# Query/key normalisation read straight from PSUM, with shorter Newton steps in the two attention norms

A Trainium2 kernel in Tile, reviewed for correctness before it was run.

## The reference

~~~python
import math
import jax, jax.numpy as jnp
from jax import lax
import numpy as np
D_MODEL = 1024
BATCH = 1
SEQ = 512
DEPTH = 2
N_MIXERS = 2
N_A_LAYERS = (DEPTH + N_MIXERS - 1) // N_MIXERS
N_B_LAYERS = DEPTH // N_MIXERS
A_HEADS = D_MODEL // 128
A_DHEAD = D_MODEL // (2 * A_HEADS)
A_VDIM = 2 * A_DHEAD
Q_BLOCK = 128
R_HEADS = max(4, D_MODEL // 256)
R_DK = D_MODEL // R_HEADS
R_DV = 2 * R_DK
CHUNK = 128
D_FF = 4 * D_MODEL
PLE_DIM = 256
EPS = 1e-6
kernel_name = "hybrid_diffattn_retnet_sqrelu_ple"
def rms_norm(x, g):
    xf = x.astype(jnp.float32)
    y = xf * lax.rsqrt(jnp.mean(xf * xf, axis=-1, keepdims=True) + EPS)
    return (y * g.astype(jnp.float32)).astype(x.dtype)
def alibi_slopes(n):
    return jnp.array([2.0 ** (-8.0 * (h + 1) / n) for h in range(n)], dtype=jnp.float32)
def diff_attention(xn, w_qkv, w_o, g_q, g_k, lam_q1, lam_k1, lam_q2, lam_k2, g_sub, lambda_init):
    B, S, _ = xn.shape
    qkv = xn @ w_qkv
    q = qkv[..., :D_MODEL].reshape(B, S, A_HEADS, 2, A_DHEAD)
    k = qkv[..., D_MODEL:2 * D_MODEL].reshape(B, S, A_HEADS, 2, A_DHEAD)
    v = qkv[..., 2 * D_MODEL:].reshape(B, S, A_HEADS, A_VDIM)
    q = rms_norm(q, g_q) * (A_DHEAD ** -0.5)
    k = rms_norm(k, g_k)
    lam = (jnp.exp(jnp.sum(lam_q1.astype(jnp.float32) * lam_k1.astype(jnp.float32)))
           - jnp.exp(jnp.sum(lam_q2.astype(jnp.float32) * lam_k2.astype(jnp.float32)))
           + lambda_init)
    slopes = alibi_slopes(A_HEADS)
    nb = S // Q_BLOCK
    q_blocks = q.reshape(B, nb, Q_BLOCK, A_HEADS, 2, A_DHEAD).transpose(1, 0, 2, 3, 4, 5)
    key_pos = jnp.arange(S)
    def one_block(args):
        qb, bi = args
        q_pos = bi * Q_BLOCK + jnp.arange(Q_BLOCK)
        s = jnp.einsum('bqhcd,bkhcd->bhcqk', qb, k).astype(jnp.float32)
        dist = q_pos[:, None] - key_pos[None, :]
        bias = -slopes[:, None, None] * dist.astype(jnp.float32)
        s = s + bias[None, :, None]
        s = jnp.where(dist[None, None, None] >= 0, s, -jnp.inf)
        a = jax.nn.softmax(s, axis=-1)
        attn = a[:, :, 0] - lam * a[:, :, 1]
        return jnp.einsum('bhqk,bkhe->bqhe', attn.astype(v.dtype), v)
    o = lax.map(one_block, (q_blocks, jnp.arange(nb)))
    o = o.transpose(1, 0, 2, 3, 4).reshape(B, S, A_HEADS, A_VDIM)
    o = rms_norm(o, g_sub) * (1.0 - lambda_init)
    return o.reshape(B, S, A_HEADS * A_VDIM) @ w_o
def retention(xn, w_in, w_out, g_gn):
    B, S, _ = xn.shape
    dt = xn.dtype
    proj = xn @ w_in
    qw, kw, vw = R_HEADS * R_DK, R_HEADS * R_DK, R_HEADS * R_DV
    q = proj[..., :qw]
    k = proj[..., qw:qw + kw] * (R_DK ** -0.5)
    v = proj[..., qw + kw:qw + kw + vw]
    gate = proj[..., qw + kw + vw:]
    N = S // CHUNK
    qc = q.reshape(B, N, CHUNK, R_HEADS, R_DK)
    kc = k.reshape(B, N, CHUNK, R_HEADS, R_DK)
    vc = v.reshape(B, N, CHUNK, R_HEADS, R_DV)
    gamma = 1.0 - 2.0 ** (-5.0 - jnp.arange(R_HEADS, dtype=jnp.float32))
    log_g = jnp.log(gamma)
    pos = jnp.arange(CHUNK, dtype=jnp.float32)
    diff = pos[:, None] - pos[None, :]
    intra_decay = jnp.where(diff[None] >= 0,
                            jnp.exp(jnp.maximum(diff, 0.0)[None] * log_g[:, None, None]),
                            0.0).astype(dt)
    q_dec = jnp.exp((pos[:, None] + 1.0) * log_g[None, :]).astype(dt)
    k_dec = jnp.exp((CHUNK - 1.0 - pos[:, None]) * log_g[None, :]).astype(dt)
    chunk_dec = jnp.exp(CHUNK * log_g).astype(dt)
    sc = jnp.einsum('bnihd,bnjhd->bnhij', qc, kc) * intra_decay[None, None]
    intra = jnp.einsum('bnhij,bnjhe->bnihe', sc, vc)
    def step(R, xs):
        q_n, k_n, v_n = xs
        cross = jnp.einsum('bihd,bhde->bihe', q_n, R) * q_dec[None, :, :, None]
        R_new = (chunk_dec[None, :, None, None] * R
                 + jnp.einsum('bjhd,bjhe->bhde', k_n * k_dec[None, :, :, None], v_n))
        return R_new, cross
    R0 = jnp.zeros((B, R_HEADS, R_DK, R_DV), dtype=dt)
    _, cross = lax.scan(step, R0, (qc.transpose(1, 0, 2, 3, 4),
                                   kc.transpose(1, 0, 2, 3, 4),
                                   vc.transpose(1, 0, 2, 3, 4)))
    o = intra + cross.transpose(1, 0, 2, 3, 4)
    o = rms_norm(o.reshape(B, S, R_HEADS, R_DV), g_gn).reshape(B, S, R_HEADS * R_DV)
    return (jax.nn.silu(gate) * o) @ w_out
def sq_relu_mlp(xn, w1, w2):
    h = jax.nn.relu(xn @ w1)
    return (h * h) @ w2
def setup_inputs(seed: int = 0) -> dict:
    key = jax.random.key(seed)
    ks = jax.random.split(key, 24)
    f32 = jnp.float32
    def nrm(k, shape, scale):
        return jax.random.normal(k, shape, f32) * scale
    def gain(k, shape):
        return 1.0 + 0.02 * jax.random.normal(k, shape, f32)
    return {
        "x": nrm(ks[0], (BATCH, SEQ, D_MODEL), 1.0),
        "p": nrm(ks[1], (DEPTH, BATCH, SEQ, PLE_DIM), 1.0),
        "norm_mix": gain(ks[2], (DEPTH, D_MODEL)),
        "norm_mlp": gain(ks[3], (DEPTH, D_MODEL)),
        "norm_pe": gain(ks[4], (DEPTH, D_MODEL)),
        "a_w_qkv": nrm(ks[5], (N_A_LAYERS, D_MODEL, 3 * D_MODEL), D_MODEL ** -0.5),
        "a_w_o": nrm(ks[6], (N_A_LAYERS, A_HEADS * A_VDIM, D_MODEL), (A_HEADS * A_VDIM) ** -0.5),
        "a_g_q": gain(ks[7], (N_A_LAYERS, A_DHEAD)),
        "a_g_k": gain(ks[8], (N_A_LAYERS, A_DHEAD)),
        "a_lam_q1": nrm(ks[9], (N_A_LAYERS, A_DHEAD), 0.1),
        "a_lam_k1": nrm(ks[10], (N_A_LAYERS, A_DHEAD), 0.1),
        "a_lam_q2": nrm(ks[11], (N_A_LAYERS, A_DHEAD), 0.1),
        "a_lam_k2": nrm(ks[12], (N_A_LAYERS, A_DHEAD), 0.1),
        "a_g_sub": gain(ks[13], (N_A_LAYERS, A_VDIM)),
        "r_w_in": nrm(ks[14], (N_B_LAYERS, D_MODEL, 2 * R_HEADS * R_DK + 2 * R_HEADS * R_DV), D_MODEL ** -0.5),
        "r_w_out": nrm(ks[15], (N_B_LAYERS, R_HEADS * R_DV, D_MODEL), (R_HEADS * R_DV) ** -0.5),
        "r_g_gn": gain(ks[16], (N_B_LAYERS, R_DV)),
        "mlp_w1": nrm(ks[17], (DEPTH, D_MODEL, D_FF), D_MODEL ** -0.5),
        "mlp_w2": nrm(ks[18], (DEPTH, D_FF, D_MODEL), 0.5 * D_FF ** -0.5),
        "pe_w_up": nrm(ks[19], (DEPTH, PLE_DIM, D_MODEL), PLE_DIM ** -0.5),
        "pe_w_gate": nrm(ks[20], (DEPTH, D_MODEL, D_MODEL), D_MODEL ** -0.5),
    }
def reference(x, p, norm_mix, norm_mlp, norm_pe,
              a_w_qkv, a_w_o, a_g_q, a_g_k, a_lam_q1, a_lam_k1, a_lam_q2, a_lam_k2, a_g_sub,
              r_w_in, r_w_out, r_g_gn,
              mlp_w1, mlp_w2, pe_w_up, pe_w_gate):
    for i in range(DEPTH):
        j = i // N_MIXERS
        h = rms_norm(x, norm_mix[i])
        if i % N_MIXERS == 0:
            lambda_init = 0.8 - 0.6 * math.exp(-0.3 * i)
            mix = diff_attention(h, a_w_qkv[j], a_w_o[j], a_g_q[j], a_g_k[j],
                                 a_lam_q1[j], a_lam_k1[j], a_lam_q2[j], a_lam_k2[j],
                                 a_g_sub[j], lambda_init)
        else:
            mix = retention(h, r_w_in[j], r_w_out[j], r_g_gn[j])
        x = x + mix
        x = x + sq_relu_mlp(rms_norm(x, norm_mlp[i]), mlp_w1[i], mlp_w2[i])
        gate = jax.nn.sigmoid(rms_norm(x, norm_pe[i]) @ pe_w_gate[i])
        x = x + gate * (p[i] @ pe_w_up[i])
    return x
_drawn_inputs = setup_inputs
def setup_inputs(seed=0):
    import zlib
    import numpy as np
    out = dict(_drawn_inputs(seed))
    spreads = {}
    factors = {'norm_mlp': 4.381,
     'norm_pe': 64.0,
     'a_g_q': 3.969,
     'a_g_k': 4.388,
     'a_lam_q1': 4.81,
     'a_lam_k1': 8.0,
     'a_g_sub': 3.858,
     'r_g_gn': 58.29,
     'a_lam_q2': 8.0,
     'a_lam_k2': 8.0}
    for name, (base, spread) in spreads.items():
        noise = np.random.default_rng([zlib.crc32(name.encode()), seed]).standard_normal(out[name].shape)
        drawn = base * np.exp(spread * noise) if base else spread * noise
        out[name] = __import__('jax').numpy.asarray(drawn.astype(out[name].dtype))
    for name, factor in factors.items():
        out[name] = (out[name] * factor).astype(out[name].dtype)
    return out
~~~

## The kernel before

This version passed the check below.

~~~python
import math
from contextlib import ExitStack
import numpy as np
import concourse.bass as bass
import concourse.tile as tile
from concourse import mybir
from concourse._compat import with_exitstack
F32 = mybir.dt.float32
F32R = mybir.dt.float32r
AF = mybir.ActivationFunctionType
ALU = mybir.AluOpType
AX = mybir.AxisListType
P = 128
T = 512
NT = T // P
D = 1024
KD = D // P
FF = 4096
PLE = 256
AH = 8
DH = 64
RH = 4
RDK = 256
RDV = 512
EPS = 1e-6
LAM_INIT = 0.8 - 0.6 * math.exp(-0.3 * 0)
MASK = 1e38
C_MIX, C_MLP, C_PE = 0, 16, 32
C_GQ, C_GK, C_GSUB, C_GGN, C_LAM = 48, 49, 50, 51, 55
N_SMALL = C_LAM + 256
RAW_BUFS, W_BUFS, SLOTS = 3, 5, 30
L_SCALE = 4
L_TURN = 6
L_S = 11
L_T = (23, 21, 21, 19)
L_HEAD = (16, 14, 16, 3)
L_KT = (3, 3, 3, 3)
L_AV = (4.5, 6.5, 5, 4)
L_N = 4
class Weights:
    def __init__(self, tc, pool, order, ahead):
        self.tc, self.nc, self.pool, self.order, self.ahead = tc, tc.nc, pool, order, ahead
        self.made = []
        self.at = 0
        self.lo_engines = (self.nc.vector,)
        self.parts = 1
        self.by_dma = False
    def load(self):
        nc = self.nc
        i = len(self.made)
        src = self.order[i]
        raw = self.pool.tile([P, 1024], F32, name=f"raw{i}", tag="raw", bufs=RAW_BUFS)
        hi = self.pool.tile([P, 1024], F32R, name=f"wh{i}", tag="wh", bufs=W_BUFS)
        lo = self.pool.tile([P, 1024], F32R, name=f"wl{i}", tag="wl", bufs=W_BUFS)
        if self.by_dma:
            self.tc.keep_in_program_order(nc.sync.dma_start(out=raw, in_=src))
            nc.scalar.copy(out=hi, in_=raw)
            nc.scalar.activation(out=lo, in_=raw, func=AF.Copy, scale=-1.0)
            nc.gpsimd.dma_start(out=lo, in_=raw, accum_op=ALU.add)
            self.made.append((hi, lo))
            return
        n = 1024 // self.parts
        for c in range(self.parts):
            s = slice(c * n, c * n + n)
            self.tc.keep_in_program_order(nc.sync.dma_start(out=raw[:, s], in_=src[:, s]))
            nc.scalar.copy(out=hi[:, s], in_=raw[:, s])
            m = n // len(self.lo_engines)
            for j, e in enumerate(self.lo_engines):
                r = slice(c * n + j * m, c * n + j * m + m)
                e.tensor_tensor(out=lo[:, r], in0=raw[:, r], in1=hi[:, r].bitcast(F32), op=ALU.subtract)
        self.made.append((hi, lo))
    def next(self):
        i = self.at
        self.at += 1
        while len(self.made) < min(i + 1 + self.ahead, len(self.order)):
            self.load()
        pair = self.made[i]
        self.made[i] = None
        return pair
@with_exitstack
def decoder_trunk(ctx: ExitStack, tc, xT, pT, small, dist, decay, ident,
                  w_v, w_qk, w_o, w_up0, w1_0, w2_0, w_g0,
                  w_rv, w_rqk, w_rg, w_ro, w_up1, w1_1, w2_1, w_g1, out):
    nc = tc.nc
    gp = ctx.enter_context(tc.tile_pool(name="gp", bufs=1))
    pp = ctx.enter_context(tc.tile_pool(name="pp", bufs=1, space=bass.MemoryType.PSUM))
    def psum(tag, bufs, name):
        return pp.tile([P, T], F32, name=name, tag=tag, bufs=bufs)
    def ps_mm(name):
        return psum("mm", 3, name)
    def ps_s(name):
        return psum("s", 2, name)
    def ps_tr(name):
        return psum("tr", 2, name)
    def ps_av(name):
        return psum("av", 1, name)
    def load(out, in_):
        tc.keep_in_program_order(nc.sync.dma_start(out=out, in_=in_))
    def slot(name, dt=F32):
        return gp.tile([P, T], dt, name=name, tag="slot", bufs=SLOTS)
    def gate_order(up, g):
        return [up[0], up[1]] + [g[i] for i in range(8)]
    order = []
    order += [w_v[i] for i in range(4)]
    order += [w_qk[i] for i in range(8)]
    order += [w_v[i] for i in range(4, 8)]
    order += [w_qk[i] for i in range(8, 16)]
    order += [w_o[i] for i in range(6)] + [w_up0[0], w_o[6], w_o[7], w_up0[1]]
    for c in range(4):
        order += [w1_0[8 * c + i] for i in range(8)]
        order += [w2_0[8 * c + i] for i in range(8)]
    order += [w_g0[i] for i in range(8)]
    for h in range(RH):
        order += [w_rv[4 * h + i] for i in range(4)]
        if h > 0:
            order += [w_ro[4 * h - 4 + i] for i in range(4)]
        order += [w_rqk[4 * h + i] for i in range(4)]
        order += [w_rg[4 * h + i] for i in range(4)]
    order += [w_up1[0], w_up1[1]]
    order += [w_ro[4 * RH - 4 + i] for i in range(4)]
    for c in range(4):
        order += [w1_1[8 * c + i] for i in range(8)]
        order += [w2_1[8 * c + i] for i in range(8)]
    order += [w_g1[i] for i in range(8)]
    W = Weights(tc, gp, order, W_BUFS - 1)
    def split_into(hi, lo, src, scale=None, lo_engine=None):
        e = lo_engine or nc.vector
        if scale is None:
            nc.scalar.copy(out=hi, in_=src)
            e.tensor_tensor(out=lo, in0=src, in1=hi.bitcast(F32), op=ALU.subtract)
        else:
            nc.scalar.activation(out=hi, in_=src, func=AF.Copy, scale=scale)
            nc.vector.scalar_tensor_tensor(
                out=lo, in0=src, scalar=scale, in1=hi.bitcast(F32), op0=ALU.mult, op1=ALU.subtract
            )
    def hilo(pool, name, src, shape=(P, T), tag=None, bufs=None, scale=None):
        tag = tag or name
        hi = pool.tile(list(shape), F32R, name=name + "h", tag=tag + "h", bufs=bufs)
        lo = pool.tile(list(shape), F32R, name=name + "l", tag=tag + "l", bufs=bufs)
        split_into(hi, lo, src, scale)
        return hi, lo
    def slots(name, src, scale=None, lo_engine=None):
        hi = slot(name + "h", F32R)
        lo = slot(name + "l", F32R)
        split_into(hi, lo, src, scale, lo_engine)
        return hi, lo
    def mm3(ps, a, b, start, stop):
        nc.tensor.matmul(ps, a[0], b[0], start=start, stop=False)
        nc.tensor.matmul(ps, a[0], b[1], start=False, stop=False)
        nc.tensor.matmul(ps, a[1], b[0], start=False, stop=stop)
    def cols(pair, *ix):
        return tuple(t[(slice(None), *ix)] for t in pair)
    def block(pair, k):
        return tuple(t.rearrange("p (a n) -> p a n", a=2)[:, k % 2, :] for t in pair)
    def token(pair, tt):
        return cols(pair, slice(tt * P, tt * P + P))
    def tiles(n, begin, unit, end, late=None, late_at=2):
        i = 0
        if late is not None:
            st = [begin(0), begin(1)]
            for j in range(2):
                for k in range(KD - 1):
                    if (j, k) == (1, late_at):
                        late[0]()
                    unit(st[j], j, k)
            for j in range(2):
                unit(st[j], j, KD - 1)
            late[1]()
            for j in range(2):
                end(st[j], j)
            i = 2
        for j in range(i, n):
            s = begin(j)
            for k in range(KD):
                unit(s, j, k)
            end(s, j)
    def make_z(src, gain_col, k, make=slot):
        zh = make(f"zh{gain_col}_{k}", F32R)
        zl = make(f"zl{gain_col}_{k}", F32R)
        split_into(zh, zl, src, sm[:, gain_col + k : gain_col + k + 1])
        return zh, zl
    def squares(acc, src, k, engine=None):
        if k == 0:
            tc.keep_in_program_order(nc.scalar.activation(out=acc, in_=src, func=AF.Square))
        else:
            sq = slot("sq")
            nc.scalar.activation(out=sq, in_=src, func=AF.Square)
            (engine or nc.gpsimd).tensor_tensor(out=acc, in0=acc, in1=sq, op=ALU.add)
    def inverse_rms(rs, ps, n):
        nc.scalar.activation(out=rs, in_=ps, func=AF.Sqrt, bias=eps, scale=1.0 / n)
        nc.vector.reciprocal(out=rs, in_=rs)
    def column_sums(ps, pair):
        nc.tensor.matmul(ps, ones_r, pair[0], start=True, stop=False)
        nc.tensor.matmul(ps, ones_r, pair[1], start=False, stop=True)
    def rs_rows(acc, name):
        rs = slot(name)
        st = {}
        def first():
            st["ps"] = ps_av(name + "p")
            column_sums(st["ps"], slots(name + "s", acc))
        def second():
            inverse_rms(rs, st["ps"], D)
        return (first, second), rs
    def rst_columns(acc, rst, name):
        ps = ps_tr(name)
        for tt in range(NT):
            nc.tensor.matmul(ps[:, tt : tt + 1], acc[:, tt * P : tt * P + P], ones[:, 0:1], start=True, stop=True)
        nc.vector.tensor_scalar(
            out=rst, in0=ps[:, 0:NT], scalar1=1.0 / D, scalar2=EPS, op0=ALU.mult, op1=ALU.add
        )
        nc.gpsimd.tensor_tensor(out=rst, in0=rst, in1=mhalf[:, 0:NT], op=ALU.pow)
    sm = gp.tile([P, N_SMALL], F32, name="sm")
    load(sm, small)
    eps = gp.tile([P, 1], F32, name="eps")
    nc.vector.memset(eps, EPS)
    ones = gp.tile([P, P], F32, name="ones")
    nc.vector.memset(ones, 1.0)
    ones_r = gp.tile([P, P], F32R, name="ones_r")
    nc.scalar.copy(out=ones_r, in_=ones)
    mhalf = gp.tile([P, 8], F32, name="mhalf")
    nc.vector.memset(mhalf, -0.5)
    warm = ps_tr("warm")
    for i in range(9):
        nc.tensor.matmul(warm[:, 0:P], ones, ones, start=True, stop=True)
    acc = slot("acc_a")
    z = []
    W.parts = 2
    for k in range(KD):
        t = slot(f"xin{k}")
        load(t, xT[k])
        z.append(make_z(t, C_MIX, k))
        if k % 2 == 0:
            W.load()
            W.parts = 1
        squares(acc, t, k)
    def up_unit(pu, wu, p, m):
        for j in range(2):
            o = (m % 4) * 256 + j * P
            mm3(pu, cols(wu[m // 4], slice(o, o + P)), p[j], j == 0, j == 1)
    dp = ctx.enter_context(tc.tile_pool(name="dp", bufs=1, space=bass.MemoryType.DRAM))
    up0 = dp.tile([KD // 2, P, 2, T], F32, name="up0")
    with tc.tile_pool(name="at", bufs=1) as ap:
        rst = ap.tile([P, NT], F32, name="rst")
        v = {}
        def put_v(ps, b, tt):
            for j in range(2):
                v[2 * b + j, tt] = hilo(
                    ap, f"v{b}{tt}{j}", ps[:, j * 256 : j * 256 + 256], shape=(P, 256), tag="v", bufs=10,
                    scale=rst[:, tt : tt + 1],
                )
        pv = [ps_mm(f"pv{tt}") if tt < 3 else ps_av(f"pv{tt}") for tt in range(NT)]
        for k in range(KD):
            if k % 2 == 0:
                w = W.next()
            for tt in range(NT):
                mm3(pv[tt], token(z[k], tt), block(w, k), k == 0, k == KD - 1)
        rst_columns(acc, rst, "prst0")
        W.by_dma = True
        idn = ap.tile([P, P], F32, name="idn")
        load(idn, ident)
        dst = ap.tile([P, T], F32, name="dst")
        load(dst, dist)
        tc.keep_in_program_order(nc.scalar.preload_act_table_set("natural_log_exp_and_others"))
        lp = ap.tile([P, 2, DH], F32, name="lp")
        lamv = sm[:, C_LAM : C_LAM + 256].rearrange("p (a b d) -> p a b d", a=2, b=2)
        nc.vector.tensor_tensor(out=lp, in0=lamv[:, :, 0, :], in1=lamv[:, :, 1, :], op=ALU.mult)
        ls = ap.tile([P, 2], F32, name="ls")
        nc.vector.tensor_reduce(out=ls, in_=lp, axis=AX.X, op=ALU.add)
        nc.scalar.activation(out=ls, in_=ls, func=AF.Exp)
        nlam = ap.tile([P, 1], F32, name="nlam")
        nc.vector.tensor_tensor(out=nlam, in0=ls[:, 1:2], in1=ls[:, 0:1], op=ALU.subtract)
        nc.vector.tensor_scalar(out=nlam, in0=nlam, scalar1=-LAM_INIT, scalar2=None, op0=ALU.add)
        gq = ap.tile([P, 1], F32, name="gq")
        nc.vector.tensor_scalar(out=gq, in0=sm[:, C_GQ : C_GQ + 1], scalar1=-(DH ** -0.5), scalar2=None, op0=ALU.mult)
        gk = sm[:, C_GK : C_GK + 1]
        gs = ap.tile([P, 1], F32, name="gs")
        nc.vector.tensor_scalar(out=gs, in0=sm[:, C_GSUB : C_GSUB + 1], scalar1=1.0 - LAM_INIT, scalar2=None, op0=ALU.mult)
        for tt in range(NT):
            put_v(pv[tt], 0, tt)
        qkt, res, eT, po, oT = {}, {}, {}, {}, {}
        aT, bias, mn, su = {}, {}, {}, {}
        def norm_qk(ps, g, tt):
            sq = slot("qks")
            nc.scalar.activation(out=sq, in_=ps, func=AF.Square, scale=rst[:, tt : tt + 1])
            t = slot("qkt")
            nc.scalar.activation(out=t, in_=ps, func=AF.Copy, scale=rst[:, tt : tt + 1])
            r = ap.tile([P, 8], F32, name="qkr", tag="qkr", bufs=3)
            nc.vector.tensor_reduce(out=r, in_=sq.rearrange("p (a d) -> p a d", a=8), axis=AX.X, op=ALU.add)
            nc.vector.tensor_scalar(out=r, in0=r, scalar1=1.0 / DH, scalar2=EPS, op0=ALU.mult, op1=ALU.add)
            y = ap.tile([P, 8], F32, name="qky", tag="qky", bufs=3)
            nc.scalar.activation(out=y, in_=r, func=AF.Ln)
            nc.scalar.activation(out=y, in_=y, func=AF.Exp, scale=-0.5)
            u = ap.tile([P, 8], F32, name="qku", tag="qku", bufs=3)
            nc.vector.tensor_tensor(out=u, in0=y, in1=y, op=ALU.mult)
            nc.vector.tensor_tensor(out=u, in0=u, in1=r, op=ALU.mult)
            nc.vector.tensor_scalar(out=u, in0=u, scalar1=-1.0, scalar2=-0.5, op0=ALU.add, op1=ALU.mult)
            nc.vector.tensor_tensor(out=u, in0=u, in1=y, op=ALU.mult)
            nc.vector.tensor_tensor(out=r, in0=u, in1=y, op=ALU.add)
            qkt[g, tt] = t, r
        def scale_qk(g, tt):
            t, r = qkt[g, tt]
            a = t.rearrange("p (a d) -> p a d", a=8)
            (
                nc.vector.tensor_tensor(
                    out=a, in0=a, in1=r.rearrange("p (a o) -> p a o", o=1).broadcast_to([P, 8, DH]), op=ALU.mult
                )
            )
        def turn_qk(g, tt):
            if tt == 0:
                for what in "qk":
                    for part in "hl":
                        res[g, what, part] = ap.tile(
                            [P, 2, T], F32R, name=f"{what}{part}{g}", tag=f"{what}{part}", bufs=2
                        )
            tf = qkt.pop((g, tt))[0]
            pt = ps_tr(f"ptqk{g}{tt}")
            for j in range(4):
                nc.tensor.transpose(pt[:, j * P : j * P + P], tf[:, j * P : j * P + P], idn)
            for n, (what, gain) in enumerate((("q", gq), ("k", gk))):
                split_into(
                    res[g, what, "h"][:, :, tt * P : tt * P + P],
                    res[g, what, "l"][:, :, tt * P : tt * P + P],
                    pt[:, 2 * n * P : 2 * n * P + 2 * P].rearrange("p (a n) -> p a n", a=2),
                    gain,
                )
        emptied = []
        def scores(g, i):
            n = P * (i + 1)
            joint = n <= T // 2
            pss = [ps_s(f"ps{g}{i}{c}") for c in range(2)] if joint else None
            made = []
            for j in range(2):
                h = 2 * g + j
                q = (res[g, "q", "h"][:, j, :], res[g, "q", "l"][:, j, :])
                k = (res[g, "k", "h"][:, j, :], res[g, "k", "l"][:, j, :])
                s = [pss[c][:, j * (T // 2) : j * (T // 2) + n] if joint else ps_s(f"ps{h}{i}{c}")[:, 0:n] for c in range(2)]
                for m in range(3):
                    for c in (0, 1) if m == 2 else (1, 0):
                        rows = slice(DH * c, DH * c + DH)
                        a = q[1 if m == 1 else 0][rows, i * P : i * P + P]
                        b = k[1 if m == 0 else 0][rows, 0:n]
                        p = nc.tensor.matmul(s[c], a, b, start=m == 0, stop=m == 2)
                        if (j if joint else 0, m, c) != (0, 0, 1):
                            tc.keep_in_program_order(p)
                        else:
                            for done in emptied:
                                tc.add_manual_dep(
                                    p.ins, done.ins.name,
                                    mybir.DependencyInfo(mybir.DependencyClass.Sync, mybir.DependencyReason.DATA),
                                    reason="the pair of banks",
                                )
                            emptied.clear()
                if joint:
                    made.append((h, s))
                else:
                    weigh(h, i, s)
            for h, s in made:
                weigh(h, i, s)
        def weigh(h, i, pss):
            if i == 0:
                bias[h] = ap.tile([P, T], F32, name="bias", tag="bias", bufs=2)
                nc.gpsimd.tensor_scalar(
                    out=bias[h], in0=dst, scalar1=2.0 ** (-8.0 * (h + 1) / AH), scalar2=0.0, op0=ALU.mult, op1=ALU.add
                )
                mn[h] = ap.tile([P, NT, 2], F32, name="mn", tag="mn", bufs=3)
                su[h] = ap.tile([P, NT, 2], F32, name="su", tag="su", bufs=3)
            n = P * (i + 1)
            es = (ap.tile([P, n], F32, name=f"e{i}", tag=f"e{i}", bufs=4), slot("es")[:, 0:n])
            for c in range(2):
                emptied.append(nc.vector.tensor_tensor_reduce(
                    out=es[c], in0=pss[c], in1=bias[h][:, T - n : T], op0=ALU.add, op1=ALU.min,
                    scale=1.0, scalar=3e38, accum_out=mn[h][:, i, c : c + 1],
                ))
                nc.scalar.activation(
                    out=es[c], in_=es[c], func=AF.Exp, scale=-1.0, bias=mn[h][:, i, c : c + 1],
                    accum_out=su[h][:, i, c : c + 1],
                )
            nc.vector.reciprocal(out=su[h][:, i, :], in_=su[h][:, i, :])
            nc.vector.tensor_scalar(
                out=es[1], in0=es[1], scalar1=su[h][:, i, 1:2], scalar2=nlam, op0=ALU.mult, op1=ALU.mult
            )
            nc.vector.scalar_tensor_tensor(
                out=es[0], in0=es[0], scalar=su[h][:, i, 0:1], in1=es[1], op0=ALU.mult, op1=ALU.add
            )
            eT[h, i] = es[0]
        def turn_a(h, kt):
            n = T - kt * P
            pt = ps_tr(f"pt{h}{kt}")
            for i in range(kt, NT):
                nc.tensor.transpose(pt[:, (i - kt) * P : (i - kt + 1) * P], eT[h, i][:, kt * P : kt * P + P], idn)
            aT[h, kt] = hilo(ap, f"aT{kt}", pt[:, 0:n], shape=(P, n), bufs=1 if kt < 2 else 2)
        def values(h, kt):
            if kt == 0:
                po[h] = ps_s(f"po{h}") if h == AH - 1 else ps_av(f"po{h}")
            j = h % 2
            mm3(
                po[h][:, kt * P : T], cols(v[h // 2, kt], slice(j * P, j * P + P)), aT.pop((h, kt)),
                kt == 0, kt == NT - 1,
            )
            if kt == NT - 1:
                sq = slot("osq")
                nc.scalar.activation(out=sq, in_=po[h], func=AF.Square)
                po[h] = po[h], sq, slots(f"osq{h}", sq, lo_engine=nc.gpsimd)
        def sub_norm(h):
            ps, sq, pair = po.pop(h)
            pn = ps_tr(f"pn{h}")
            column_sums(pn, pair)
            nc.scalar.activation(out=sq, in_=pn, func=AF.Ln, bias=eps, scale=1.0 / P)
            nc.scalar.activation(out=sq, in_=sq, func=AF.Exp, scale=-0.5)
            u = slot("osu")
            nc.scalar.activation(out=u, in_=sq, func=AF.Square)
            nc.vector.scalar_tensor_tensor(out=u, in0=pn, scalar=P * EPS, in1=u, op0=ALU.add, op1=ALU.mult)
            nc.gpsimd.tensor_scalar(out=u, in0=u, scalar1=-0.5 / P, scalar2=1.5, op0=ALU.mult, op1=ALU.add)
            nc.vector.scalar_tensor_tensor(out=sq, in0=ps, scalar=gs, in1=sq, op0=ALU.mult, op1=ALU.mult)
            nc.vector.tensor_tensor(out=sq, in0=sq, in1=u, op=ALU.mult)
            oT[h] = slots(f"oT{h}", sq)
        plan = []
        def place(pos, fn, *args):
            plan.append((pos, len(plan), fn, args))
        cur = {}
        def token_unit(what, b, tt, k):
            if tt == 0 and k == 0:
                cur["blk"] = [W.next() for _ in range(4)]
            if k == 0:
                cur[tt] = (ps_s if (what, b) == ("qk", 0) and tt < 2 else ps_mm)(f"p{what}{b}{tt}")
            mm3(cur[tt], token(z[k], tt), block(cur["blk"][k // 2], k), k == 0, k == KD - 1)
            if k == KD - 1:
                (put_v if what == "v" else norm_qk)(cur[tt], b, tt)
        pos = 0
        qk_at = {}
        for what, b in (("qk", 0), ("qk", 1), ("v", 1), ("qk", 2), ("qk", 3)):
            if what == "qk":
                qk_at[b] = pos
            for tt in range(NT):
                for k in range(KD):
                    p = tt * KD + k if tt < 2 else 2 * KD + 4 * (k // 2) + 2 * (tt % 2) + k % 2
                    place(pos + p, token_unit, what, b, tt, k)
            pos += NT * KD
        x, zn = [], []
        st = {"w": {}, "ps": {}}
        groups = ((0, 4), (4, 2), (6, 2))
        def out_unit(g, m, j):
            first, n = groups[g]
            per = 8 // n
            if (g, m // per) not in st["w"]:
                st["w"][g, m // per] = W.next()
            if j == 0:
                st["ps"][m] = (ps_s if (g, m) == (2, 3) else ps_mm)(f"po{g}{m}_")
            o = ((m % per) * n + j) * P
            ps = st["ps"][m]
            mm3(ps, cols(st["w"][g, m // per], slice(o, o + P)), oT[first + j], j == 0, j == n - 1)
            if j == n - 1:
                if g == 0:
                    t = slot(f"x{m}")
                    load(t, xT[m])
                    x.append(t)
                nc.vector.tensor_tensor(out=x[m], in0=x[m], in1=ps, op=ALU.add)
                if g == 2:
                    if m == 0:
                        st["acc"] = slot("acc_0")
                    zn.append(make_z(x[m], C_MLP, m))
                    squares(st["acc"], x[m], m, nc.vector)
        pus = {}
        def past(name, tag, dt):
            return ap.tile([P, 2, T], dt, name=name, tag=tag, bufs=2)
        def early_up(m):
            if m == 0:
                p32 = past("p32", "qh", F32)
                load(p32, pT[0])
                ph, pl = past("p0h", "ql", F32R), past("p0l", "kl", F32R)
                split_into(ph, pl, p32)
                pus["p"] = [cols((ph, pl), j) for j in range(2)]
                pus["w"] = []
            if m % 4 == 0:
                pus["w"].append(W.next())
            pu = (ps_tr if m % 2 == 0 else ps_s)(f"pu0{m}")
            up_unit(pu, pus["w"], pus["p"], m)
            if m % 2 == 0:
                pus["t"] = past(f"pus{m}", ("kh", "kh", "qh", "ql")[m // 2], F32)
            nc.scalar.copy(out=pus["t"][:, m % 2, :], in_=pu)
            if m % 2 == 1:
                nc.scalar.dma_start(out=up0[m // 2], in_=pus["t"])
        units = [(out_unit, (g, m, j)) for g in range(2) for m in range(KD) for j in range(groups[g][1])]
        units += [(early_up, (m,)) for m in range(0, 2)]
        units += [(out_unit, (2, m, j)) for j in range(2) for m in range(4)]
        units += [(early_up, (m,)) for m in range(2, 4)]
        units += [(out_unit, (2, m, j)) for m in range(4, KD) for j in range(2)]
        units += [(early_up, (m,)) for m in range(4, KD)]
        for fn, u in units:
            place(pos, fn, *u)
            pos += 1
        for g in range(4):
            s = qk_at[g]
            for tt in range(NT):
                e = s + (7, 15, 30, 34)[tt]
                place(e + L_SCALE, scale_qk, g, tt)
                place(e + L_TURN, turn_qk, g, tt)
                place(e + L_S, scores, g, tt)
            t0 = s + NT * KD - 1 + L_T[g]
            for j in range(2):
                for kt in range(NT):
                    tp = t0 + L_HEAD[g] * j + L_KT[g] * kt
                    place(tp, turn_a, 2 * g + j, kt)
                    place(tp + L_AV[g], values, 2 * g + j, kt)
                place(tp + L_AV[g] + L_N, sub_norm, 2 * g + j)
        for _, _, fn, args in sorted(plan, key=lambda s: s[:2]):
            fn(*args)
        z, acc = zn, st["acc"]
    def embedding(pl, layer):
        p32 = pl.tile([P, 2, T], F32, name=f"p32_{layer}", tag="p32")
        load(p32, pT[layer])
        return [hilo(pl, f"p{layer}{j}", p32[:, j, :], tag=f"p{j}") for j in range(2)]
    def mlp(z, acc, layer, late_at=2):
        late, rs = rs_rows(acc, f"rsm{layer}")
        nacc = None
        zn = []
        with tc.tile_pool(name=f"mlp{layer}", bufs=1) as mp:
            for c in range(4):
                hs = []
                def begin(f):
                    if (layer, c, f) == (0, 0, 4):
                        W.by_dma = False
                    return W.next(), ps_mm(f"ph{layer}{c}{f}")
                def unit(s, f, k):
                    mm3(s[1], cols(s[0], slice(k * P, k * P + P)), z[k], k == 0, k == KD - 1)
                def end(s, f):
                    t = mp.tile([P, T], F32, name="ht", tag="ht", bufs=3)
                    nc.vector.scalar_tensor_tensor(out=t, in0=s[1], scalar=0.0, in1=rs, op0=ALU.max, op1=ALU.mult)
                    nc.scalar.activation(out=t, in_=t, func=AF.Square)
                    hs.append(hilo(mp, "h", t, bufs=10))
                tiles(8, begin, unit, end, late if c == 0 else None, late_at)
                for m in range(KD):
                    w = W.next()
                    ps = ps_mm(f"py{layer}{c}{m}")
                    for f in range(8):
                        mm3(ps, cols(w, slice(f * P, f * P + P)), hs[f], f == 0, f == 7)
                    nc.vector.tensor_tensor(out=x[m], in0=x[m], in1=ps, op=ALU.add)
                    if c == 3:
                        if m == 0:
                            nacc = slot(f"acc_p{layer}")
                        zn.append(make_z(x[m], C_PE + 8 * layer, m))
                        squares(nacc, x[m], m)
        return zn, nacc
    def gated_embedding(z, acc, p, layer, last, make=slot, made=None):
        late, rs = rs_rows(acc, f"rsp{layer}")
        st = {"acc": None}
        zn = []
        with tc.tile_pool(name=f"gate{layer}", bufs=1) as ap:
            wu = [W.next() for _ in range(2)] if made is None else None
            def begin(m):
                if made is None:
                    pu = ps_tr(f"pu{layer}{m}")
                    up_unit(pu, wu, p, m)
                else:
                    pu = made(ap, m)
                return W.next(), ps_mm(f"pg{layer}{m}") if whole(m) else None, pu
            def whole(m):
                return not last or m < KD - 1
            def unit(s, m, k):
                if whole(m):
                    mm3(s[1], cols(s[0], slice(k * P, k * P + P)), z[k], k == 0, k == KD - 1)
            def end(s, m):
                w, pg, pu = s
                n = T if whole(m) else T // 2
                for c in range(0, T, n):
                    r = slice(c, c + n)
                    if not whole(m):
                        pg = ps_mm(f"pg{layer}{m}{c}")
                        for k in range(KD):
                            mm3(pg[:, r], cols(w, slice(k * P, k * P + P)), cols(z[k], r), k == 0, k == KD - 1)
                    t = ap.tile([P, T], F32, name="gt", tag="gt", bufs=3)
                    nc.vector.tensor_tensor(out=t[:, r], in0=pg[:, r], in1=rs[:, r], op=ALU.mult)
                    nc.scalar.activation(out=t[:, r], in_=t[:, r], func=AF.Sigmoid)
                    nc.vector.tensor_tensor(out=t[:, r], in0=pu[:, r], in1=t[:, r], op=ALU.mult)
                    nc.vector.tensor_tensor(out=x[m][:, r], in0=x[m][:, r], in1=t[:, r], op=ALU.add)
                    if last:
                        nc.sync.dma_start(out=out[m][:, r], in_=x[m][:, r])
                if not last:
                    if m == 0:
                        st["acc"] = slot(f"acc_m{layer}")
                    zn.append(make_z(x[m], C_MIX + 8, m, make))
                    squares(st["acc"], x[m], m)
            tiles(KD, begin, unit, end, late)
        return zn, st["acc"]
    with tc.tile_pool(name="zp", bufs=1) as zp:
        def zslot(name, dt):
            return zp.tile([P, T], dt, name=name, tag="z", bufs=16)
        def back(pool, m):
            t = pool.tile([P, T], F32, name="put", tag="put", bufs=4)
            load(t, up0[m // 2][:, m % 2, :])
            return t
        z, acc = mlp(z, acc, 0)
        z, acc = gated_embedding(z, acc, None, 0, False, zslot, made=back)
        late, rs = rs_rows(acc, "rsr")
        zn = []
        with tc.tile_pool(name="ret", bufs=1) as ap:
            rst = ap.tile([P, NT], F32, name="rst1")
            def late_first():
                rst_columns(acc, rst, "prst1")
                late[0]()
            def project(h, go):
                last = h == RH - 1
                pss, ws = {}, {}
                def out_unit(m, j):
                    if m % 2 == 0 and j == 0:
                        ws[m // 2] = W.next()
                    if j == 0:
                        pss[m] = ps_s(f"rx{h}{m}") if last and m in (3, 4) else ps_mm(f"rx{h}{m}")
                    o = (m % 2) * 512 + j * P
                    mm3(pss[m], cols(ws[m // 2], slice(o, o + P)), go[j], j == 0, j == 3)
                    if j == 3:
                        nc.vector.tensor_tensor(out=x[m], in0=x[m], in1=pss[m], op=ALU.add)
                        if last:
                            if m == 0:
                                pss["acc"] = slot("acc_1")
                            zn.append(make_z(x[m], C_MLP + 8, m))
                            squares(pss["acc"], x[m], m)
                if last:
                    for j in range(4):
                        for m in range(4):
                            out_unit(m, j)
                for m in range(4 if last else 0, KD):
                    for j in range(4):
                        out_unit(m, j)
                return pss.get("acc")
            go_before = None
            for h in range(RH):
                dec = ap.tile([P, T], F32, name="dec", tag="dec", bufs=2)
                load(dec, decay[h])
                blk = [W.next() for _ in range(4)]
                v = []
                def begin(tt):
                    return ps_mm(f"rv{h}{tt}")
                def unit(ps, tt, k):
                    mm3(ps, token(z[k], tt), block(blk[k // 2], k), k == 0, k == KD - 1)
                def end(ps, tt):
                    v.append(hilo(ap, "rv", ps, bufs=5, scale=rst[:, tt : tt + 1]))
                tiles(NT, begin, unit, end, (late_first, late[1]) if h == 0 else None, late_at=5)
                if h > 0:
                    project(h - 1, go_before)
                if h == RH - 1:
                    p1 = embedding(ap, 1)
                qk = []
                for n in range(4):
                    w = W.next()
                    ps = ps_mm(f"rqk{h}{n}")
                    for k in range(KD):
                        mm3(ps, cols(w, slice(k * P, k * P + P)), z[k], k == 0, k == KD - 1)
                    t = ap.tile([P, T], F32, name="rt", tag="rt", bufs=4)
                    nc.vector.tensor_tensor(out=t, in0=ps, in1=rs, op=ALU.mult)
                    qk.append(slots("rqk", t))
                ts = []
                gate = {}
                def gate_units(et, first, last):
                    if first == 0:
                        gate[et] = W.next(), ps_mm(f"rg{h}{et}")
                    w, ps = gate[et]
                    for k in range(first, last):
                        mm3(ps, cols(w, slice(k * P, k * P + P)), z[k], k == 0, k == KD - 1)
                    if last == KD:
                        t = ap.tile([P, T], F32, name="rt", tag="rt", bufs=4)
                        nc.vector.tensor_tensor(out=t, in0=ps, in1=rs, op=ALU.mult)
                        nc.scalar.activation(out=t, in_=t, func=AF.Silu)
                        ts.append(t)
                gate_units(0, 0, 4)
                sc = []
                for jt in range(NT):
                    n = T - jt * P
                    ps = ps_s(f"rs{h}{jt}")
                    for dt in range(2):
                        mm3(
                            ps[:, 0:n], cols(qk[2 + dt], slice(jt * P, jt * P + P)), cols(qk[dt], slice(jt * P, T)),
                            dt == 0, dt == 1,
                        )
                    t = ap.tile([P, T], F32, name="rt", tag="rt", bufs=4)
                    nc.vector.tensor_tensor(out=t[:, 0:n], in0=ps[:, 0:n], in1=dec[:, 0:n], op=ALU.mult)
                    sc.append(hilo(ap, f"sc{jt}", t[:, 0:n], shape=(P, n), bufs=1))
                gate_units(0, 4, KD)
                os_ = []
                oacc = slot("oacc")
                for et in range(4):
                    ps = ps_tr(f"ro{h}{et}")
                    for jt in range(NT):
                        mm3(ps[:, jt * P : T], cols(v[jt], slice(et * P, et * P + P)), sc[jt], jt == 0, jt == NT - 1)
                    o = slot("ro")
                    nc.scalar.copy(out=o, in_=ps)
                    squares(oacc, ps, et)
                    os_.append(o)
                ohl = slots("oacc", oacc)
                go = []
                ro = slot("ror")
                def gated(et):
                    o = os_[et]
                    nc.vector.scalar_tensor_tensor(
                        out=o, in0=o, scalar=sm[:, C_GGN + et : C_GGN + et + 1], in1=ro, op0=ALU.mult, op1=ALU.mult
                    )
                    nc.gpsimd.tensor_tensor(out=o, in0=o, in1=ts[et], op=ALU.mult)
                    go.append(slots("go", o))
                gate_units(1, 0, KD)
                gate_units(2, 0, 2)
                pn = ps_av(f"rn{h}")
                column_sums(pn, ohl)
                inverse_rms(ro, pn, RDV)
                gate_units(2, 2, KD)
                gated(0)
                gated(1)
                gate_units(3, 0, KD)
                gated(2)
                gated(3)
                go_before = go
            wu = [W.next() for _ in range(2)]
            made = []
            for m in range(KD):
                pu = (ps_tr if m % 2 == 0 else ps_s)(f"pu1{m}")
                up_unit(pu, wu, p1, m)
                t = zslot(f"pus{m}", F32)
                nc.scalar.copy(out=t, in_=pu)
                made.append(t)
            acc = project(RH - 1, go_before)
            z = zn
        z, acc = mlp(z, acc, 1, late_at=5)
        gated_embedding(z, acc, None, 1, True, made=lambda pool, m: made[m])
def _moving(w):
    n = w.shape[1] // 512
    return w.reshape(4, 2, P, n, 512).transpose(3, 0, 2, 1, 4).reshape(4 * n, P, 1024)
def _still(w, m):
    k = w.shape[0] // P
    n = w.shape[1] // P
    return w.reshape(k, P, n // m, m, P).transpose(2, 1, 3, 0, 4).reshape(n // m, P, m * k * P)
def _layout(a):
    a = {k: np.asarray(v) for k, v in a.items()}
    f = {}
    x = a["x"][0]
    f["xT"] = x.T.reshape(KD, P, T)
    f["pT"] = a["p"][:, 0].transpose(0, 2, 1).reshape(2, 2, P, T).transpose(0, 2, 1, 3)
    def col(v):
        return v.reshape(-1, P).T
    lam = np.concatenate([a[n][0] for n in ("a_lam_q1", "a_lam_k1", "a_lam_q2", "a_lam_k2")])
    f["small"] = np.concatenate(
        [col(a["norm_mix"]), col(a["norm_mlp"]), col(a["norm_pe"]), col(np.tile(a["a_g_q"][0], 2)),
         col(np.tile(a["a_g_k"][0], 2)), col(a["a_g_sub"][0]), col(a["r_g_gn"][0]),
         np.broadcast_to(lam, (P, 256))], axis=1)
    rel = np.arange(P)[:, None] - (np.arange(T)[None, :] - (T - P))
    f["dist"] = np.where(rel >= 0, rel, MASK).astype(np.float32)
    gamma = 1.0 - 2.0 ** (-5.0 - np.arange(RH))
    fwd = np.arange(T)[None, :] - np.arange(P)[:, None]
    f["decay"] = np.where(
        fwd >= 0, np.exp(np.maximum(fwd, 0)[None] * np.log(gamma)[:, None, None]) * RDK ** -0.5, 0.0
    ).astype(np.float32)
    f["ident"] = np.eye(P, dtype=np.float32)
    wq = a["a_w_qkv"][0]
    f["w_v"] = _moving(wq[:, 2 * D :])
    f["w_qk"] = _moving(
        np.concatenate([wq[:, o + 256 * g : o + 256 * g + 256] for g in range(4) for o in (0, D)], axis=1))
    f["w_o"] = np.concatenate(
        [_still(a["a_w_o"][0][P * h : P * h + P * n], 8 // n) for h, n in ((0, 4), (4, 2), (6, 2))])
    for i in range(2):
        f[f"w_up{i}"] = _still(a["pe_w_up"][i], 4)
        w1, w2 = a["mlp_w1"][i], a["mlp_w2"][i]
        f[f"w1_{i}"] = _still(w1, 1)
        f[f"w2_{i}"] = np.concatenate([_still(w2[1024 * c : 1024 * c + 1024], 1) for c in range(4)])
        f[f"w_g{i}"] = _still(a["pe_w_gate"][i], 1)
    wr = a["r_w_in"][0]
    f["w_rv"] = _moving(wr[:, 2 * D : 4 * D])
    f["w_rqk"] = np.concatenate(
        [_still(wr[:, o + RDK * h : o + RDK * h + RDK], 1) for h in range(RH) for o in (0, D)])
    f["w_rg"] = _still(wr[:, 4 * D :], 1)
    f["w_ro"] = np.concatenate([_still(a["r_w_out"][0][512 * h : 512 * h + 512], 2) for h in range(RH)])
    return f
_ORDER = ["xT", "pT", "small", "dist", "decay", "ident", "w_v", "w_qk", "w_o", "w_up0", "w1_0", "w2_0", "w_g0",
          "w_rv", "w_rqk", "w_rg", "w_ro", "w_up1", "w1_1", "w2_1", "w_g1"]
def kernel(**inputs):
    import concourse.bacc as bacc
    from concourse.bass_utils import run_bass_kernel_spmd
    nc = bacc.Bacc("TRN2", target_bir_lowering=False, num_devices=1)
    laid = _layout(inputs)
    arrays, args = {}, []
    for name in _ORDER:
        a = np.ascontiguousarray(laid[name])
        arrays[f"in_{name}"] = a
        args.append(nc.dram_tensor(f"in_{name}", a.shape, mybir.dt.from_np(a.dtype), kind="ExternalInput").ap())
    out = nc.dram_tensor("out_xT", (KD, P, T), F32, kind="ExternalOutput").ap()
    with tile.TileContext(nc) as tc:
        decoder_trunk(tc, *args, out)
    r = run_bass_kernel_spmd(nc, [arrays], core_ids=[0])
    got = r.results[0]["out_xT"]
    return np.ascontiguousarray(got.reshape(D, T).T).reshape(1, T, D)
~~~

## The change

The change removes work from the attention phase. `norm_qk` no longer makes a copy of the projection scaled by `rst`. It squares the raw PSUM tile, adds `EPS` times the row's mean square (`epsq`) in place of `EPS`, and lets `scale_qk` multiply the PSUM tile by the finished factor on its way into SBUF. The Newton refinement becomes three Vector instructions, and `sub_norm` folds its constants into `gs`, so that one GpSimd pass disappears and two Vector instructions finish the job.

~~~diff
--- before.py
+++ after.py
@@ -200,16 +200,17 @@
             column_sums(st["ps"], slots(name + "s", acc))
         def second():
             inverse_rms(rs, st["ps"], D)
         return (first, second), rs
-    def rst_columns(acc, rst, name):
+    def rst_columns(acc, rst, name, ms=None):
         ps = ps_tr(name)
         for tt in range(NT):
             nc.tensor.matmul(ps[:, tt : tt + 1], acc[:, tt * P : tt * P + P], ones[:, 0:1], start=True, stop=True)
+        ms = ms or rst
         nc.vector.tensor_scalar(
-            out=rst, in0=ps[:, 0:NT], scalar1=1.0 / D, scalar2=EPS, op0=ALU.mult, op1=ALU.add
+            out=ms, in0=ps[:, 0:NT], scalar1=1.0 / D, scalar2=EPS, op0=ALU.mult, op1=ALU.add
         )
-        nc.gpsimd.tensor_tensor(out=rst, in0=rst, in1=mhalf[:, 0:NT], op=ALU.pow)
+        nc.gpsimd.tensor_tensor(out=rst, in0=ms, in1=mhalf[:, 0:NT], op=ALU.pow)
     sm = gp.tile([P, N_SMALL], F32, name="sm")
     load(sm, small)
     eps = gp.tile([P, 1], F32, name="eps")
     nc.vector.memset(eps, EPS)
@@ -253,9 +254,11 @@
             if k % 2 == 0:
                 w = W.next()
             for tt in range(NT):
                 mm3(pv[tt], token(z[k], tt), block(w, k), k == 0, k == KD - 1)
-        rst_columns(acc, rst, "prst0")
+        epsq = ap.tile([P, NT], F32, name="epsq")
+        rst_columns(acc, rst, "prst0", epsq)
+        nc.vector.tensor_scalar(out=epsq, in0=epsq, scalar1=EPS, scalar2=None, op0=ALU.mult)
         W.by_dma = True
         idn = ap.tile([P, P], F32, name="idn")
         load(idn, ident)
         dst = ap.tile([P, T], F32, name="dst")
@@ -273,39 +276,37 @@
         gq = ap.tile([P, 1], F32, name="gq")
         nc.vector.tensor_scalar(out=gq, in0=sm[:, C_GQ : C_GQ + 1], scalar1=-(DH ** -0.5), scalar2=None, op0=ALU.mult)
         gk = sm[:, C_GK : C_GK + 1]
         gs = ap.tile([P, 1], F32, name="gs")
-        nc.vector.tensor_scalar(out=gs, in0=sm[:, C_GSUB : C_GSUB + 1], scalar1=1.0 - LAM_INIT, scalar2=None, op0=ALU.mult)
+        nc.vector.tensor_scalar(out=gs, in0=sm[:, C_GSUB : C_GSUB + 1], scalar1=-(1.0 - LAM_INIT) / (2.0 * P), scalar2=None, op0=ALU.mult)
         for tt in range(NT):
             put_v(pv[tt], 0, tt)
         qkt, res, eT, po, oT = {}, {}, {}, {}, {}
         aT, bias, mn, su = {}, {}, {}, {}
         def norm_qk(ps, g, tt):
             sq = slot("qks")
-            nc.scalar.activation(out=sq, in_=ps, func=AF.Square, scale=rst[:, tt : tt + 1])
-            t = slot("qkt")
-            nc.scalar.activation(out=t, in_=ps, func=AF.Copy, scale=rst[:, tt : tt + 1])
+            nc.scalar.activation(out=sq, in_=ps, func=AF.Square)
             r = ap.tile([P, 8], F32, name="qkr", tag="qkr", bufs=3)
             nc.vector.tensor_reduce(out=r, in_=sq.rearrange("p (a d) -> p a d", a=8), axis=AX.X, op=ALU.add)
-            nc.vector.tensor_scalar(out=r, in0=r, scalar1=1.0 / DH, scalar2=EPS, op0=ALU.mult, op1=ALU.add)
+            nc.vector.tensor_scalar(
+                out=r, in0=r, scalar1=1.0 / DH, scalar2=epsq[:, tt : tt + 1], op0=ALU.mult, op1=ALU.add
+            )
             y = ap.tile([P, 8], F32, name="qky", tag="qky", bufs=3)
             nc.scalar.activation(out=y, in_=r, func=AF.Ln)
             nc.scalar.activation(out=y, in_=y, func=AF.Exp, scale=-0.5)
             u = ap.tile([P, 8], F32, name="qku", tag="qku", bufs=3)
-            nc.vector.tensor_tensor(out=u, in0=y, in1=y, op=ALU.mult)
-            nc.vector.tensor_tensor(out=u, in0=u, in1=r, op=ALU.mult)
-            nc.vector.tensor_scalar(out=u, in0=u, scalar1=-1.0, scalar2=-0.5, op0=ALU.add, op1=ALU.mult)
-            nc.vector.tensor_tensor(out=u, in0=u, in1=y, op=ALU.mult)
-            nc.vector.tensor_tensor(out=r, in0=u, in1=y, op=ALU.add)
+            nc.vector.tensor_tensor(out=u, in0=y, in1=r, op=ALU.mult)
+            nc.vector.scalar_tensor_tensor(out=u, in0=u, scalar=-0.5, in1=y, op0=ALU.mult, op1=ALU.mult)
+            nc.vector.scalar_tensor_tensor(out=r, in0=u, scalar=1.5, in1=y, op0=ALU.add, op1=ALU.mult)
+            qkt[g, tt] = ps, r
+        def scale_qk(g, tt):
+            ps, r = qkt[g, tt]
+            t = slot("qkt")
+            nc.vector.tensor_tensor(
+                out=t.rearrange("p (a d) -> p a d", a=8), in0=ps.rearrange("p (a d) -> p a d", a=8),
+                in1=r.rearrange("p (a o) -> p a o", o=1).broadcast_to([P, 8, DH]), op=ALU.mult,
+            )
             qkt[g, tt] = t, r
-        def scale_qk(g, tt):
-            t, r = qkt[g, tt]
-            a = t.rearrange("p (a d) -> p a d", a=8)
-            (
-                nc.vector.tensor_tensor(
-                    out=a, in0=a, in1=r.rearrange("p (a o) -> p a o", o=1).broadcast_to([P, 8, DH]), op=ALU.mult
-                )
-            )
         def turn_qk(g, tt):
             if tt == 0:
                 for what in "qk":
                     for part in "hl":
@@ -409,11 +410,10 @@
             nc.scalar.activation(out=sq, in_=sq, func=AF.Exp, scale=-0.5)
             u = slot("osu")
             nc.scalar.activation(out=u, in_=sq, func=AF.Square)
             nc.vector.scalar_tensor_tensor(out=u, in0=pn, scalar=P * EPS, in1=u, op0=ALU.add, op1=ALU.mult)
-            nc.gpsimd.tensor_scalar(out=u, in0=u, scalar1=-0.5 / P, scalar2=1.5, op0=ALU.mult, op1=ALU.add)
-            nc.vector.scalar_tensor_tensor(out=sq, in0=ps, scalar=gs, in1=sq, op0=ALU.mult, op1=ALU.mult)
-            nc.vector.tensor_tensor(out=sq, in0=sq, in1=u, op=ALU.mult)
+            nc.vector.scalar_tensor_tensor(out=u, in0=u, scalar=-3.0 * P, in1=sq, op0=ALU.add, op1=ALU.mult)
+            nc.vector.scalar_tensor_tensor(out=sq, in0=ps, scalar=gs, in1=u, op0=ALU.mult, op1=ALU.mult)
             oT[h] = slots(f"oT{h}", sq)
         plan = []
         def place(pos, fn, *args):
             plan.append((pos, len(plan), fn, args))
~~~

## The check

The check is the build for the chip, then a run in the instruction-level simulator with its race detector on. The run must end, and the outputs must be finite and agree with the reference within bounds. The ways it can end:

A. it passes
B. a data race: two accesses to the same memory (SBUF, PSUM or DRAM) that nothing orders, a PSUM bank conflict among them
C. a semaphore race: a wait that different increments can meet, or an increment or clear that is not ordered with a wait and can change what the wait sees
D. deadlock or hang: instructions wait on each other for ever, whether the build finds the cycle, the simulator stops, or the run times out
E. NaN or inf turns up in an output or on the way
F. wrong values: finite, but they differ from the reference by more than the check allows
G. a read of memory that was never written or still holds another tile's data, or an access out of bounds
H. the build refuses the kernel: no space, an operand or instruction that the hardware rules do not allow, or a check of the builder such as low-precision accumulation
I. the chip stops the program with an error

## The review, before the run

**Algebra, checked and safe.**
- The old factor was `rst/sqrt(rst²·m + EPS)`. It equals `1/sqrt(m + EPS/rst²)`, and `1/rst²` is the value left in `ms`, so `epsq = EPS·ms` is right.
- The Newton step `((y·r)·-0.5)·y`, then `(u+1.5)·y`, is the usual one.
- In `sub_norm`, write w for (mean + EPS)·y². Then `(P·w − 3P)·y`, times `-(1-LAM_INIT)/(2P)`, gives `(1.5 − 0.5w)·y·(1-LAM_INIT)`.

**Operands, checked and safe.**
- `scale_qk` has one PSUM input (`ps`) and one SBUF input (`r`). The `sub_norm` instructions likewise have at most one PSUM input each. The Trainium skill's page "PSUM — Partial Sum Buffer" allows VectorE only one.
- `epsq` is written by Vector, read by the GpSimd `pow`, then rescaled in place. These are ordinary tile accesses that Tile orders.
- The `rst_columns` call without `ms` still works in place.

**Bank lifetimes.** The projection tile was formerly finished with in `norm_qk`. Its last reader is now `scale_qk`, at `e + L_SCALE`, four positions after `e`.

Tag `mm`, 3 banks:
- Within a block, first writes are at s+0, 8, 16, 18, and the next block starts at s+32. Releases are at s+11, 19, 34, 38.
- s+18 needs the release at s+11, s+32 needs s+19, s+40 needs s+34, and s+48 needs s+38. All hold.
- After the last block, `out_unit` writes at 160, 164 and 168 need releases at 147, 162 and 166. These hold too.

Tag `s`, 2 banks, is the least trusted place. `token_unit` puts the first two tiles of `("qk", 0)` there:
- (0,0) is released by `scale_qk(0,0)` at 7+4 = 11.
- (0,1) is released by `scale_qk(0,1)` at 15+4 = 19.
- `scores(0,0)` is placed at 7+11 = 18. It is `joint` (n = 128), so it wants both banks: `pss = [ps_s(f"ps{g}{i}{c}") for c in range(2)] if joint else None`.

Its first matmul (m=0, c=1) takes the bank of (0,0). The second (m=0, c=0) must wait for the bank of (0,1), hence for `scale_qk(0,1)`, which is one position later in the code. Before the change that bank was free after `norm_qk(0,1)` at 15.

A late release alone could be cured by running `scale_qk(0,1)` early, since its data are ready. But the change also moved `t = slot("qkt")` into `scale_qk`, so this instruction first-writes a tile of tag `slot`. Tiles of one tag are first written in code order. Between positions 18 and 19 stand the tiles of `weigh(0,0)` and `weigh(1,0)`: `slot("es")[:, 0:n]`, first written by the `tensor_tensor_reduce` for c=1.

That instruction reads `pss[1]`, which is complete only after the matmul (m=2, c=1). All score matmuls but the first are held by `tc.keep_in_program_order(p)`, so (m=2, c=1) comes after the blocked (m=0, c=0). The cycle is:

1. matmul into `pss[0]` waits for the bank of (0,1);
2. that bank waits for `scale_qk(0,1)`;
3. `scale_qk(0,1)` waits for its `qkt` turn behind both `es` tiles;
4. the `es` tiles wait for the score matmuls behind step 1.

The 30 buffers of `slot` do not help, because the block is the order and not the count. Before the change `qkt` was first written in `norm_qk(0,1)` at position 15, ahead of `es`, so neither edge existed. The build should find the cycle.

**Other risks.** Mixing an immediate `scalar1` with a pointer `scalar2` looks legal. Space barely changes: `epsq` is four columns. No read of unwritten memory was found.

Chances: A 10%, B 2%, C 1%, D 79%, E 1%, F 2%, G 1%, H 3%, I 1%.

Forecast: D

## The result

The version deadlocked.

~~~text
DeadlockException: Deadlock detected!
Tile bias_874 (needed by I-875, InstTensorScalarPtr from kernel.py::363) is waiting for a slot of tag 'bias' (without tag= or offset=, a tile's tag is its name) of pool 'at' (bufs=2); all of that tag's slots are held by bias_510, bias_523.
Tile ps000_496 (needed by I-499, InstMatmult from kernel.py::343) is waiting for a slot of tag 's' of pool 'pp' (bufs=2); all of that tag's slots are held by pqk01_433, ps001_497.
Tile wh13_650 (needed by I-653, InstTensorCopy from kernel.py::57) is waiting for a slot of tag 'wh' of pool 'gp' (bufs=5); all of that tag's slots are held by wh10_383, wh11_390, wh12_643, wh8_369, wh9_376.
Tile wl13_651 (needed by I-654, InstActivation from kernel.py::58) is waiting for a slot of tag 'wl' of pool 'gp' (bufs=5); all of that tag's slots are held by wl10_384, wl11_391, wl12_644, wl8_370, wl9_377.
Tile pqk11_720 (needed by I-721, InstMatmult from kernel.py::148) is waiting for a slot of tag 'mm' of pool 'pp' (bufs=3); all of that tag's slots are held by pqk02_485, pqk03_492, pqk10_670.
Tile raw16_1043 (needed by I-1046, InstDMACopy from kernel.py::56) is waiting for a slot of tag 'raw' of pool 'gp' (bufs=3); all of that tag's slots are held by raw13_649, raw14_656, raw15_663.
If the tiles on a line above must be live at the same time, raise bufs= for their tag or give some of them another tag.
  line 783, in kernel: with tile.TileContext(nc) as tc:
~~~

## The repair

A later version passed the same check. Against the failing version:

~~~diff
--- before.py
+++ after.py
@@ -422,7 +422,7 @@
             if tt == 0 and k == 0:
                 cur["blk"] = [W.next() for _ in range(4)]
             if k == 0:
-                cur[tt] = (ps_s if (what, b) == ("qk", 0) and tt < 2 else ps_mm)(f"p{what}{b}{tt}")
+                cur[tt] = ((ps_s, ps_av)[tt] if (what, b) == ("qk", 0) and tt < 2 else ps_mm)(f"p{what}{b}{tt}")
             mm3(cur[tt], token(z[k], tt), block(cur["blk"][k // 2], k), k == 0, k == KD - 1)
             if k == KD - 1:
                 (put_v if what == "v" else norm_qk)(cur[tt], b, tt)
~~~

## Why

**The lines.** Two edits in `norm_qk` and `scale_qk` act together. `qkt[g, tt] = ps, r` keeps the projection's PSUM bank alive until `scale_qk` reads it. `t = slot("qkt")` now stands in `scale_qk`, so the first write of that SBUF tile moved there too.

**Code order for group 0** (s = 0), by `place` positions:
- 8: the first matmul of projection tile (0,1) takes a bank of tag `s`. This is the holder, `pqk01_433`.
- 11: `scale_qk(0,0)` frees the bank of (0,0).
- 15: `norm_qk(0,1)` squares the tile but no longer finishes with it.
- 18: `scores(0,0)` is `joint`, so it wants two `s` banks, `ps001` and `ps000`. The matmul into `ps000_496` is the waiter, I-499.
- 19: `scale_qk(0,1)` is the last reader of the holder.

The holder is first written before the waiter, but its last reader comes after the waiter.

**The cycle.** The score loop starts with c=1, so `ps001_497` takes the bank of (0,0). The next matmul, c=0, finds the other bank held by `pqk01_433`. The tool prints exactly this pair.

`scale_qk(0,1)` could run early, since its inputs come from position 15. But it first-writes a tile of tag `slot`, and tiles of one tag are first written in code order. Ahead of it stand the `slot("es")` tiles of `weigh` for heads 0 and 1. Each is first written by the c=1 `tensor_tensor_reduce`, which needs the last c=1 score matmul (m=2). `tc.keep_in_program_order(p)` puts that matmul behind the blocked one.

No line of the message says that tag `slot` is full, which fits a wait for order rather than for space.

**The other lines of the message follow from this.**
- `pqk11_720` (position 40) needs a bank of tag `mm`. `pqk02` and `pqk03` are freed by `scale_qk` calls at 34 and 38, whose `qkt` tiles queue behind that of (0,1).
- `wh8` to `wh11` are the weights of block `("qk", 1)`, which cannot finish. `wh13`, `wl13` and then `raw16` wait behind them.
- `bias_874` is the third bias tile, so head 2. The first two are held until `weigh(0,3)` and `weigh(1,3)`.

**The repair.** The one changed line picks `(ps_s, ps_av)[tt]`, so projection (0,1) goes to the single `av` bank. Both `s` banks then depend only on things earlier than position 18: the bank of (0,0) is freed at 11, and the other is not taken by a projection. The scores run, the `es` tiles are written, and `scale_qk(0,1)` follows in its turn.

The `av` bank is otherwise idle at that time. `pv3` leaves it at `put_v`, earlier in the code, and `po0` first needs it at 58.5 (0 + 31 + 23 + 4.5). This removes the edge that closed the cycle, so it is a cure and not a silenced check.

**Not involved.** `epsq`, the `ms` argument of `rst_columns`, the shorter Newton steps and the refolded `gs` all stay unchanged in the version that passed.

**Not settled.** The tag-order link through `qkt` and `es` is inferred, since the message lists slot waits only. The exact effect of `keep_in_program_order` is not printed either. An untried alternative is `L_SCALE = 2`, which puts `scale_qk(0,1)` at 17, ahead of the scores (not run).

## On a chip

The exception is raised while the kernel is being built, at `with tile.TileContext(nc) as tc:`, so no program reaches a chip and nothing can hang there. The fault lies in slot allocation and tile ordering rather than in a rule of the hardware; this rests on the tool message and the code.

## The review in hindsight

The review was right, and the message names the same waiter and holder: `ps000` behind `pqk01`, with `ps001` in the other bank.

The deciding step was not to stop at the longer bank lifetime. It noted that "A late release alone could be cured by running `scale_qk(0,1)` early", and then looked for what prevents that. The moved `t = slot("qkt")` supplied the answer, because it put the tile's first write behind both `es` tiles in the order of the tag.

Numbering the positions (15, 18, 19) made the overlap visible for projection (0,1) in tag `s`, while the same arithmetic cleared tag `mm`. The tool's `mm` line is a consequence of the stall and does not contradict that clearance.

One link, the effect of `keep_in_program_order` on the m=2 matmul, was taken from its name.

## What to carry to other kernels

When a change lets a later step read PSUM directly in place of an early copy, list every bank of that tag and check that its new last reader comes, in code order, before the next tile that needs the bank. If it comes later, check whether that reader can run early: a first write of a tile of a shared tag ties it to the code order of that tag, however many buffers the tag has. Giving the long-lived tile a bank of another tag that is idle at that time removed the cycle here.
